# A change to a kernel

A Trainium2 kernel in raw Bass. Each change is traced through the code before it is run; then its result is given, and at the end why.

## The inputs

From the reference program:

~~~python
D_MODEL = 1024
BATCH = 1
SEQ = 512
DEPTH = 1
CHUNK = 64
EPS = 1e-6
FFN_DIM = 2816
GLA_HEADS = 4
GLA_DK = D_MODEL // 2
GLA_DV = D_MODEL
GLA_HK = GLA_DK // GLA_HEADS
GLA_HV = GLA_DV // GLA_HEADS
GLA_GK_RANK = 16
GLA_GATE_NORM = 16.0
SSM_D_INNER = 2 * D_MODEL
SSM_HEADDIM = 64
SSM_HEADS = SSM_D_INNER // SSM_HEADDIM
SSM_GROUPS = 8
SSM_HPG = SSM_HEADS // SSM_GROUPS
SSM_DSTATE = 128
SSM_CONV = 4
SSM_CONV_DIM = SSM_D_INNER + 2 * SSM_GROUPS * SSM_DSTATE
ATT_HEADS = 16
ATT_HD = D_MODEL // ATT_HEADS
ATT_W = ATT_HEADS * ATT_HD
ATT_LEFT_CHUNKS = 8
ATT_MAX_REL = 256
N_BRANCH = 3
IN_SIZES = (GLA_DK, GLA_DK, GLA_DV, GLA_DV, GLA_GK_RANK, SSM_D_INNER, SSM_CONV_DIM, SSM_HEADS, ATT_W, ATT_W, ATT_W, N_BRANCH * D_MODEL)
N_IN = sum(IN_SIZES)
kernel_name = 'hybrid_gla_ssd_chunkattn_macaron'
F32 = jnp.float32
~~~

The reference program's inputs, by name, type and shape:

~~~text
x: float32 [1, 512, 1024]
ffn1_norm: float32 [1, 1024]
ffn1_w_gate: float32 [1, 1024, 2816]
ffn1_w_up: float32 [1, 1024, 2816]
ffn1_w_down: float32 [1, 2816, 1024]
mix_norm: float32 [1, 1024]
w_in: float32 [1, 1024, 15408]
gla_w_gk: float32 [1, 16, 512]
gla_b_gk: float32 [1, 512]
gla_norm: float32 [1, 256]
ssm_conv_w: float32 [1, 4, 4096]
ssm_conv_b: float32 [1, 4096]
ssm_dt_bias: float32 [1, 32]
ssm_A_log: float32 [1, 32]
ssm_D: float32 [1, 32]
ssm_norm: float32 [1, 2048]
attn_rel_bias: float32 [1, 513, 16]
gate_bias: float32 [1, 3072]
w_branch_gla: float32 [1, 1024, 1024]
w_branch_ssm: float32 [1, 2048, 1024]
w_branch_attn: float32 [1, 1024, 1024]
w_out: float32 [1, 1024, 1024]
ffn2_norm: float32 [1, 1024]
ffn2_w_gate: float32 [1, 1024, 2816]
ffn2_w_up: float32 [1, 1024, 2816]
ffn2_w_down: float32 [1, 2816, 1024]
final_norm: float32 [1024]
~~~

## The kernel

This version passes the check below. Parts that the changes do not touch are left out, as marked.

~~~python
from contextlib import ExitStack
import numpy as np
import concourse.bass as bass
from concourse import mybir
F32 = mybir.dt.float32
F32R = mybir.dt.float32r
ALU = mybir.AluOpType
ACT = mybir.ActivationFunctionType
P = 128
T = 512
D = 1024
KT = D // P
FFN = 2816
FT = FFN // P
TT = T // P
# ... lines 16 to 18 left out
NG = 8
HPG = 4
HS = NG * HPG
# ... lines 22 to 35 left out
N_MERGE1 = N_SSM + 6 * NG
# ... lines 37 to 45 left out
W_MERGE1 = W_SSM + 6 * NG
# ... lines 47 to 52 left out
C_ALOG = C_GRP + 6 * NG
# ... lines 54 to 75 left out
ROUND = {
    "scalar": {
        "conv_begun": 4, "conv_tanh": 4, "x_copied": 1, "b_copied": 1, "decay_exp": 1, "z_tanh": 2,
        "ssm_squares": 4, "ssm_scaled_act": 2, "ssm_hi": 2,
        "gla_exp": 1, "gla_kt_copied": 1, "gla_r_tanh": 2, "gla_squares": 4, "gla_hi": 2,
        "att_qk_hi": 4, "att_p": 4, "att_pt_a": 4, "att_hi": 2,
# ... lines 82 to 93 stand in the diff
        "gla_a_done": 1, "gla_kt_turned": 1, "gla_u_done": 2, "gla_o_done": 1, "gla_turned": 1,
        "att_s": 2, "att_s_mid": 2, "att_turned": 4, "att_pv": 2,
    },
}
PER = {name: k for sems in ROUND.values() for name, k in sems.items()}
def after(name, r, j=0):
    return PER[name] * (r + 1) + j + 1
def last(name, r):
    return PER[name] * (r + 1) + PER[name] if not isinstance(r, int) or r >= 0 else PER[name]
def build(nc, a, out):
    ctx = ExitStack()
    with ctx:
        def sb(name, shape, dt=F32, stack=None):
            return (stack or ctx).enter_context(nc.sbuf_tensor(name, shape, dt))
        h = sb("h", [P, KT, T])
        r = ExitStack()
        UH = sb("UH", [P, KT, T], F32R, r)
        UL = sb("UL", [P, KT, T], F32R, r)
        r.close()
        r = ExitStack()
        GH = sb("GH", [P, KT, T], F32R, r)
        GL = sb("GL", [P, KT, T], F32R, r)
# ... lines 116 to 122 stand in the diff
        WH01 = sb("WH01", [P, 2 * SLAB + TM_LATER], F32R)
        causal = sb("causal", [P, CH])
        half_gate_bias = sb("half_gate_bias", [P, 3 * KT])
        sb("gap0", [P, 112 - CH - 3 * KT])
# ... lines 127 to 143 left out
        late = ExitStack()
# ... lines 145 to 149 left out
        late.close()
# ... lines 151 to 153 left out
        early = ExitStack()
# ... lines 155 to 159 left out
        early.close()
        early = ExitStack()
        sb("first_gate", [P, T], F32, early)
        cum_rows = sb("cum_rows", [P, 2 * T], F32, early)
        early.close()
# ... lines 165 to 167 left out
        r = ExitStack()
        acc = sb("acc", [P, T], F32, r)
        sq = sb("sq", [P, 4, T], F32, r)
        HH = sb("HH", [P, FT, T], F32R, r)
        HL = sb("HL", [P, FT, T], F32R, r)
        hid = sb("hid", [P, RING, T], F32, r)
        r.close()
# ... lines 175 to 180 stand in the diff
        SL = sb("SL", [P, 2 * NG, T], F32R, r)
        w = ExitStack()
        XT = sb("XT", [P, 2, T], F32, w)
        BT = sb("BT", [P, T], F32, w)
# ... lines 185 to 188 left out
        prep = ExitStack()
        dtv = sb("dtv", [P, T], F32, prep)
        dtw = sb("dtw", [P, 6, P], F32, prep)
        prep.close()
        XDT = sb("XDT", [P, TT, 256], F32, w)
        XTE = sb("XTE", [P, TT, 256], F32, w)
        prep = ExitStack()
        un = sb("un", [P, KT, T], F32, prep)
        prep.close()
        XD = sb("XD", [P, TT, 256], F32, w)
        BK = sb("BK", [P, TT, P], F32, w)
        prep = ExitStack()
        cum_turned = sb("cum_turned", [P, P], F32, prep)
        prep.close()
# ... lines 203 to 206 left out
        Y = sb("Y", [P, TT, 256], F32, w)
# ... lines 208 to 211 left out
        w.close()
        r.close()
        r = ExitStack()
        w = ExitStack()
# ... lines 216 to 225 left out
        w.close()
# ... lines 227 to 229 left out
        w = ExitStack()
# ... lines 231 to 239 left out
        w.close()
        w = ExitStack()
# ... lines 242 to 248 left out
        w.close()
        w = ExitStack()
        MH = sb("MH", [P, KT, T], F32R, w)
        ML = sb("ML", [P, KT, T], F32R, w)
        w.close()
        r.close()
# ... lines 255 to 257 left out
        I34 = ctx.enter_context(nc.psum_tensor("I34", [P, 2 * T], F32))
        kept_rows = nc.dram_tensor("kept_rows", (2, TT * HS, CH), F32, kind="Internal").ap()
        sems = {}
        def sem(name):
            sems[name] = ctx.enter_context(nc.semaphore(name))
            return sems[name]
        slab_landed = [sem(f"slab_landed{s}") for s in range(RING)]
        split_hi, split_lo, slab_done = sem("split_hi"), sem("split_lo"), sem("slab_done")
        g_free = [sem(f"g_free{s}") for s in range(3)]
        gate_scaled, gate_ready, gate_rms, hid_ready, hh_ready, hl_ready = (
            sem("gate_scaled"), sem("gate_ready"), sem("gate_rms"), sem("hid_ready"), sem("hh_ready"), sem("hl_ready"))
        h_updated, squared, acc_updated = sem("h_updated"), sem("squared"), sem("acc_updated")
        acc_clear = sem("acc_clear")
        norm_sums, norm_var, norm_rstd, norm_bc = (
            sem("norm_sums"), sem("norm_var"), sem("norm_rstd"), sem("norm_bc"))
        ut_ready, uh_ready, ul_ready = sem("ut_ready"), sem("uh_ready"), sem("ul_ready")
        rms_ready, raw_taps, z_scaled, z_gated = (
            sem("rms_ready"), sem("raw_taps"), sem("z_scaled"), sem("z_gated"))
        x_landed = [sem(f"x_landed{m}") for m in range(KT)]
        first_landed, first_hi, first_lo, second_hi = (
# ... lines 278 to 284 stand in the diff
        dt_act, dt_dve, dt_pe = sem("dt_act"), sem("dt_dve"), sem("dt_pe")
        rows_turned, rows_copied, rows_kept, rows_landed, decay_bounded = (
            sem("rows_turned"), sem("rows_copied"), sem("rows_kept"), sem("rows_landed"), sem("decay_bounded"))
        gk_act, gk_dve, gk_pe, gk_pool = sem("gk_act"), sem("gk_dve"), sem("gk_pe"), sem("gk_pool")
        bias_landed = [sem(f"bias_landed{s}") for s in range(2)]
        bias_masked = sem("bias_masked")
        taps = sem("taps")
        for group in ROUND.values():
            for name in group:
                sem(name)
        def inc(ins, name):
            return ins.then_inc(sems[name], 1)
        HID0, GATE0, RES0 = 2, 1, 2
        def token_major(n):
            for base, rounds, places in ((N_SSM, NG, (4, 5)), (N_GLA, HG, (1, 2, 4, 5)), (N_ATT, NQ, (4, 5))):
# ... lines 300 to 305 left out
        def update(c):
            bank, k = c % 2, c // 2 % 2
            return (I01, I34)[c // 4][:, bank * T + k * 256:bank * T + (k + 1) * 256]
# ... lines 309 to 315 left out
        def head_psum(e, col, width):
            if col < 2 * T:
                return (I01, I34)[e][:, col:col + width]
# ... lines 319 to 321 left out
        def _(sp):
            slabs = a["slabs"]
            def load(n):
                sp.dma_start(RAW[:, n.slot:n.slot + 1, :],
                             slabs[bass.ds(n.value, 1)].rearrange("s p c -> p s c")
                             ).then_inc(slab_landed[n.slot], 16)
            sp.dma_start(cst[:, 0:C_CONV], a["cst"][:, 0:C_CONV]).then_inc(cst_landed, 16)
            cut = FIRST_PIECE * P
            sp.dma_start(RAW[:, 0, 0:cut], slabs[0, :, 0:cut]).then_inc(first_landed, 16)
            sp.dma_start(RAW[:, 0, cut:SLAB], slabs[0, :, cut:SLAB]).then_inc(slab_landed[0], 16)
            for m in range(X_BY_ACT, KT):
                sp.dma_start(h[:, m, :], a["x"][:, m, :]).then_inc(x_landed[m], 16)
            load(At(1))
            sp.wait_ge(x_landed[KT - 1], 16)
            load(At(2))
            sp.dma_start(cst[:, C_CONV:], a["cst"][:, C_CONV:]).then_inc(cst_rest, 16)
            sp.wait_ge(consts, N_CONSTS)
            for k in range(3):
                sp.dma_start(wgk_raw[32 * k:32 * k + 16, :], a["wgk"]).then_inc(wgk_landed, 16)
            def next_load(n):
                sp.wait_ge(split_lo, n.value - (RING - 1))
                load(n)
            def loads(begin, end):
# ... lines 345 to 347 left out
                with sp.Fori(whole, end // RING) as i:
                    for j in range(RING):
                        next_load(At(j, i, RING))
                for n in range(end // RING * RING, end):
# ... lines 352 to 361 stand in the diff
            next_load(At(ahead))
            move_y(0, (2, 3))
            with sp.Fori(0, NG - 2) as i:
# ... lines 365 to 369 left out
            loads(ahead + 6 * (NG - 2) + 1, N_SLABS)
            for m in range(0, KT, 2):
                sp.wait_ge(out_ready, m + 2)
                sp.dma_start(out[:, m:m + 2, HALVES[0]], h[:, m:m + 2, HALVES[0]]).then_inc(stored, 16)
            for m in range(1, KT, 2):
                sp.wait_ge(out_ready, KT + m + 1)
                sp.dma_start(out[:, m, HALVES[1]], h[:, m, HALVES[1]]).then_inc(stored, 16)
        @block.gpsimd
        def _(pool):
# ... lines 379 to 403 left out
                pool.wait_ge(norm_var, 4 + half_no)
                cols = slice(2 * half_no, 2 * half_no + 2)
                nc.gpsimd.tensor_tensor(rstd4[:, cols], var4[:, cols], minus_half[:, cols], ALU.pow).then_inc(norm_rstd, 1)
# ... lines 407 to 412 stand in the diff
                pool.wait_ge(sems["ssm_scaled_act"], last("ssm_scaled_act", g - 1))
                inc(nc.gpsimd.tensor_tensor(var4[:, 0:TT], ss4[:], four_eps[:], ALU.add), "ssm_var")
                pool.wait_ge(sems["ssm_var"], after("ssm_var", g))
                inc(nc.gpsimd.tensor_tensor(rstd4[:, 0:TT], var4[:, 0:TT], minus_half[:, 0:TT], ALU.pow), "ssm_rstd")
            def gla(hd):
                pool.wait_ge(sems["gla_var"], after("gla_var", hd))
                inc(nc.gpsimd.tensor_tensor(rstd4[:, 0:TT], var4[:, 0:TT], minus_half[:, 0:TT], ALU.pow), "gla_rstd")
            def ffn(f):
# ... lines 421 to 424 left out
                with pool.Fori(0, FT // 3) as i:
# ... lines 426 to 430 left out
            pool.wait_ge(wgk_split, 1)
            nc.gpsimd.tensor_tensor(WGK[32:64, :], wgk_raw[32:64, :], WGK[32:64, :].bitcast(F32),
                                    ALU.subtract).then_inc(wgk_split, 1)
# ... lines 434 to 443 stand in the diff
            for hd in range(HG - 1):
                gla(hd)
            k_last = At(W_GLA + 6 * (HG - 1) + 3)
# ... lines 447 to 455 left out
        def _(pe):
# ... lines 457 to 659 left out
            def ssm_turn(g):
                pe.wait_ge(sems["conv_done"], last("conv_done", g))
                pe.wait_ge(sems["ssm_y"], last("ssm_y", g - 1))
# ... lines 663 to 670 left out
            def ssm_cb_u(g):
# ... lines 672 to 683 left out
                pe.wait_ge(sems["ssm_y"], after("ssm_y", g - 1, 0))
# ... lines 685 to 695 left out
            def ssm_inter(g):
                pe.wait_ge(sems["ssm_chain"], last("ssm_chain", g))
                for c in range(NCH):
                    if c == NCH - 2:
                        pe.wait_ge(sems["m_ready"], after("m_ready", g))
# ... lines 701 to 730 left out
            def output_half(n, wn, half_no, thirds=range(3)):
# ... lines 732 to 735 left out
                ins = blocks(G[:, wn.slot, :], n, half_no * KT, half_no * KT + KT, SH, SL, half_no == 0,
# ... lines 737 to 769 left out
            def ssm_turn_back(g):
                turn_back(Y, I34, ("ssm_scaled", "ssm_scaled_act"), g, "ssm_turned")
# ... lines 772 to 774 left out
            with pe.Fori(1, NG - 1) as i:
# ... lines 776 to 778 left out
            g = NG - 1
# ... lines 780 to 782 left out
            pe.wait_ge(sems["ssm_lo"], last("ssm_lo", 3))
# ... lines 784 to 789 left out
            output_half(n + 3, wn + 3, 0)
            need_slab(n + 4)
            pe.wait_ge(sems["ssm_lo"], last("ssm_lo", NG - 2))
            output_part(n + 4, wn + 1, KT, 2 * KT - 2, SH, SL, False, False)
# ... lines 794 to 800 stand in the diff
                dst = (I01[:, 0:T], I01[:, T:], I34[:, 0:T], I34[:, T:])[hd]
                ins = mm(dst, WGK[:, hd * P:(hd + 1) * P], LR[:], start=True, stop=True)
            ins.then_inc(gk_pe, 1)
            output_part(n + 4, wn + 1, 2 * KT - 2, 2 * KT, SH, SL, False, True, KT - 2)
            output_part(n + 5, wn + 3, 2 * KT - 2, 2 * KT, SH, SL, False, True, KT - 2)
            with pe.Fori(0, 2) as i:
# ... lines 807 to 811 left out
            def gla_a(hd):
# ... lines 813 to 819 left out
                for j in range(TT):
                    ins = nc.tensor.transpose(I34[:, j * P:(j + 1) * P], KT_[:, j * P:(j + 1) * P], ident[:])
# ... lines 822 to 851 left out
            for hd in range(HG - 1):
                project(At(N_GLA + 6 * (hd + 1)), At(W_GLA + 6 * (hd + 1)), GLA_KINDS, {
                    0: lambda: gla_a(hd), 1: lambda: gla_u(hd), 4: lambda: gla_o(hd),
                    8: lambda: turn_back(GO, I34, ("gla_o_ready",), hd, "gla_turned")})
# ... lines 856 to 960 left out
        def _(act):
# ... lines 962 to 968 left out
            A = nc.scalar.activation
# ... lines 970 to 976 left out
            def raw_hi(m, stage):
# ... lines 978 to 982 left out
                A(UH[:, bass.ds(m, 1), :].rearrange("p a t -> p (a t)"), h[:, bass.ds(m, 1), :].rearrange("p a t -> p (a t)"),
                  ACT.Copy, scale=cst[:, bass.ds((C_N1, C_NM, C_N2)[k] + m, 1)]).then_inc(uh_ready, 1)
            def square(m, k, slot, wait=True):
# ... lines 986 to 990 left out
                A(sq[:, slot, :], h[:, bass.ds(m, 1), :].rearrange("p a t -> p (a t)"), ACT.Square).then_inc(squared, 1)
# ... lines 992 to 996 left out
            def ffn(f):
# ... lines 998 to 1000 left out
                def tile(ft, n, t, weights=True):
# ... lines 1002 to 1004 left out
                    A(hid[:, t, :], hid[:, t, :], ACT.Silu).then_inc(gate_ready, 1)
# ... lines 1006 to 1021 left out
                def down(m, n, t):
# ... lines 1023 to 1032 left out
                    if f and isinstance(m, int) and m == KT - 1:
                        act.wait_ge(acc_updated, 8 * 3 + m + 1)
                        for half_no in range(2):
                            act.wait_ge(h_updated, RES0 + 16 + KT + half_no)
                            cols = HALVES[half_no]
                            A(sq[:, t, cols], h[:, m, cols], ACT.Square).then_inc(squared, 1)
# ... lines 1039 to 1045 left out
            def dt_exp():
                act.wait_ge(cst_rest, 16)
                act.wait_ge(dt_dve, DT_ABS)
                A(dtw[:, 2, :], dtw[:, 1, :], ACT.Exp, scale=-1.0).then_inc(dt_act, 1)
                A(minus_a[:], cst[:, C_ALOG:C_ALOG + HS], ACT.Exp).then_inc(dt_act, 1)
# ... lines 1051 to 1062 left out
            def decays_bound(g):
                act.wait_ge(sems["seg_ready"], after("seg_ready", g))
                A(M[:], M[:], ACT.Relu, scale=-1.0).then_inc(decay_bounded, 1)
# ... lines 1066 to 1068 left out
            def decay_exps():
                act.wait_ge(dt_pe, 2)
                flat = SC[:].rearrange("p r h -> p (r h)")
                nc.scalar.copy(flat[:, 24 * HS:28 * HS], I34[:, 0:128]).then_inc(dt_act, 1)
                A(flat[:, 12 * HS:16 * HS], I34[:, 0:128], ACT.Exp).then_inc(dt_act, 1)
                A(flat[:, 8 * HS:12 * HS], I34[:, 128:256], ACT.Exp).then_inc(dt_act, 1)
                for odd, src in enumerate((I34[:, 256:384], I34[:, T:T + 128])):
                    A(SC[:, 16 + odd:24:2, :], src.rearrange("p (c h) -> p c h", h=HS), ACT.Exp).then_inc(dt_act, 1)
            def conv_begin(p, t, n, wn, weights=True):
# ... lines 1078 to 1083 left out
                act.wait_ge(sems["conv_done"], after("conv_done", p, t - 2))
# ... lines 1085 to 1104 left out
            def z_tanh(p, n, wn):
                act.wait_ge(slab_done, n.value + 2)
                act.wait_ge(sems["conv_done"], last("conv_done", p))
# ... lines 1108 to 1110 left out
            def ssm_copy_exp(g, n=None):
                act.wait_ge(sems["xb_turned"], after("xb_turned", g))
                act.wait_ge(sems["ssm_y"], last("ssm_y", g - 1))
                act.wait_ge(sems["group_norm"], after("group_norm", g))
                for rr in range(HPG):
                    ins = A(XD[:, :, rr * CH:(rr + 1) * CH],
                            I01[:].rearrange("p (j c) -> p j c", j=TT)[:, :, rr * CH:(rr + 1) * CH], ACT.Copy,
                            scale=ggrp[:, 2 + rr:3 + rr])
# ... lines 1119 to 1123 left out
            def squares(src, dump, dst, name, g, scale=1.0):
                for j in range(TT):
                    act.wait_ge(sems[name], after(name, g, j - 1))
                    inc(A(dump[:], src(j), ACT.Square, scale=scale, accum_out=dst[:, j:j + 1]), name)
            def ssm_squares(g):
                act.wait_ge(sems["ssm_y"], last("ssm_y", g))
                act.wait_ge(sems["ssm_chain"], last("ssm_chain", g))
                squares(lambda j: Y[:, j, :], ssm_dump, ss4, "ssm_squares", g, 1.0 / 16)
            def ssm_scale(g):
                act.wait_ge(sems["ssm_rstd"], last("ssm_rstd", g))
                for j in range(TT // 2):
                    inc(A(Y[:, j, :], Y[:, j, :], ACT.Copy, scale=rstd4[:, j:j + 1]), "ssm_scaled_act")
            def evict_hi(src, dstH, k0, scale, turned, g, name):
                act.wait_ge(sems[turned], last(turned, g))
                for f in range(2):
                    inc(A(dstH[:, bass.ds(k0 + f, 1), :].rearrange("p a t -> p (a t)"), src[:, f * T:(f + 1) * T],
                          ACT.Copy, scale=scale[f]), name)
            ssm_norm_cols = [ggrp[:, f:f + 1] for f in range(2)]
            gla_norm_cols = [cst[:, C_GN + f:C_GN + f + 1] for f in range(2)]
            def gate_tanh(wn, slot, n, col):
                act.wait_ge(slab_done, n.value + 1)
                A(gate_th[:, slot, :], G[:, wn.slot, :], ACT.Tanh, bias=half_gate_bias[:, bass.ds(col, 1)],
                  scale=0.5).then_inc(g_free[wn.slot], 1)
# ... lines 1147 to 1176 left out
            def ssm_first():
# ... lines 1178 to 1193 left out
                rows_load(0)
                raw_z(n + 4, wn + 4)
                conv_begin(1, 0, n + 6, wn + 6, False)
                ssm_copy_exp(0, n + 8)
# ... lines 1198 to 1210 stand in the diff
                for f in range(2):
                    inc(A(SH[:, 2 * NG - 2 + f, :], I34[:, f * T:(f + 1) * T], ACT.Copy, scale=ssm_norm_cols[f]), "ssm_hi")
            def ssm_round(p, n, wn, inner, not_last=True):
                first = isinstance(p, int) and p == 1
                for t in range(4):
                    if first and t == 0:
                        hi(n + 3)
                    else:
                        conv_begin(p, t, n + t, wn + t, t > 0)
                    if t == 0 and not first:
                        ssm_copy_exp(inner, n + 3)
                    if first and t == 1:
# ... lines 1223 to 1231 stand in the diff
                decays_bound(p)
                if not_last:
                    rows_load(p + 1)
                z_tanh(p, n + 4, wn + 4)
# ... lines 1236 to 1239 left out
            with act.Fori(0, NG - 3) as i:
                ssm_round(i + 2, At(N_SSM + 12, i, 6), At(W_SSM + 12, i, 6), i + 1)
            ssm_round(NG - 1, At(N_SSM + 6 * (NG - 1)), At(W_SSM + 6 * (NG - 1)), NG - 2, False)
            g = NG - 1
            n, wn = At(N_MERGE1), At(W_MERGE1)
            gate_tanh(wn, 0, n, KT)
            hi(n + 3)
# ... lines 1247 to 1254 stand in the diff
            for s in (6, 7, 8):
                hi(n + s)
            act.preload_act_table_set("natural_log_exp_and_others")
            for hd in range(HG):
                act.wait_ge(gk_dve, 2 * (hd + 1))
                A(EX[:, hd, :], EX[:, hd, :], ACT.Exp, scale=-1.0).then_inc(gk_act, 1)
                act.wait_ge(gk_act, 2 * hd + 1)
                A(EX[:, hd, :], EX[:, hd, :], ACT.Ln, bias=1.0).then_inc(gk_act, 1)
# ... lines 1263 to 1271 left out
            def gla_exps(p):
                act.wait_ge(sems["gla_t"], last("gla_t", p))
                A(EX[:, 0, :], TB[:, 0, :], ACT.Exp, scale=1 / GATE_NORM)
                A(EX[:, 1, :], TB[:, 0, :], ACT.Exp, scale=-1 / GATE_NORM)
                A(EX[:, 2, :], BB[:, p, :], ACT.Exp, scale=1 / GATE_NORM)
                A(EX[:, 3, :], TB[:, 1, :], ACT.Exp, scale=1 / GATE_NORM)
                act.wait_ge(sems["gla_chain"], last("gla_chain", p - 1))
                b_last = BB[:, p, :].rearrange("p (c t) -> p c t", t=CH)[:, :, CH - 1]
                inc(A(EL[:], b_last, ACT.Exp, scale=1 / GATE_NORM), "gla_exp")
            def gla_proj(p, n, wn, inner):
# ... lines 1282 to 1285 left out
                if inner is not None:
                    act.wait_ge(sems["gla_kt_turned"], after("gla_kt_turned", inner))
                    inc(nc.scalar.copy(KK[:].rearrange("p j c -> p (j c)"), I34[:, 0:T]), "gla_kt_copied")
# ... lines 1289 to 1296 left out
                if inner is not None:
                    gla_squares(inner)
# ... lines 1299 to 1301 left out
                for s in range(2):
                    inc(A(GTH[:, s, :], G[:, (wn + 4 + s).slot, :], ACT.Tanh, scale=0.5), "gla_r_tanh")
                hi(n + 7)
                hi(n + 8)
                if inner is not None:
                    evict_hi(I34, GH, 2 * inner, gla_norm_cols, "gla_turned", inner, "gla_hi")
# ... lines 1308 to 1320 left out
            def att_out(q, t, n, wn):
# ... lines 1322 to 1324 left out
                inc(A((AQH, AKH)[kind][:, f, :], G[:, (wn + t).slot, :], ACT.Copy, scale=(ATT_SCALE, 1.0)[kind]),
# ... lines 1326 to 1365 left out
            def merge2_part(nt, kind, n, wn, ahead=True):
# ... lines 1367 to 1370 left out
                if kind == 3:
                    act.wait_ge(m_final, nt + 1)
                    A(MH[:, bass.ds(nt, 1), :].rearrange("p a t -> p (a t)"),
                      merged[:, bass.ds(nt, 1), :].rearrange("p a t -> p (a t)"), ACT.Copy,
                      scale=0.5).then_inc(mh_ready, 1)
# ... lines 1376 to 1418 left out
        def _(dve):
# ... lines 1420 to 1426 left out
            def tile_of(ap, k):
                return ap[:, bass.ds(k, 1), :].rearrange("p a t -> p (a t)")
            def lo(n):
# ... lines 1430 to 1432 left out
                V.tensor_tensor(slab(WL, n), RAW[:, n.slot, :], slab(WH, n).bitcast(F32),
                                ALU.subtract).then_inc(split_lo, 1)
# ... lines 1435 to 1441 left out
            def raw_lo(m, stage):
                dve.wait_ge(uh_ready, 8 * stage + m + 1)
                col = (C_N1, C_NM, None, C_N2)[stage]
                V.scalar_tensor_tensor(tile_of(UL, m), tile_of(h, m), cst[:, bass.ds(col + m, 1)],
                                       tile_of(UH, m).bitcast(F32), ALU.mult, ALU.subtract).then_inc(ul_ready, 1)
# ... lines 1447 to 1449 left out
            def take_rms(k):
                dve.wait_ge(norm_bc, k + 1)
                V.tensor_copy(rms[:], I34[:, 0:T]).then_inc(rms_ready, 1)
# ... lines 1453 to 1476 left out
            def ffn(f):
                n0, nd = (N_FFN1, N_DOWN1) if f == 0 else (N_FFN2, N_DOWN2)
                def tile(ft, n, t):
                    first = isinstance(ft, int) and ft == 0
# ... lines 1481 to 1499 left out
                    V.tensor_tensor(tile_of(HL, ft), hid[:, t, :], tile_of(HH, ft).bitcast(F32),
                                    ALU.subtract).then_inc(hl_ready, 1)
# ... lines 1502 to 1579 left out
            def norm_mixer():
# ... lines 1581 to 1583 left out
                def scaled_lo(m):
                    dve.wait_ge(uh_ready, 16 + m + 1)
                    V.tensor_tensor(NL[:, m, :], un[:, m, :], NH[:, m, :].bitcast(F32),
                                    ALU.subtract).then_inc(ul_ready, 1)
# ... lines 1588 to 1617 left out
                V.tensor_tensor(LR[64:LR_ROWS, :], dtv[64:LR_ROWS, :], LR[64:LR_ROWS, :].bitcast(F32),
                                ALU.subtract).then_inc(lr_ready, 1)
                for m in range(4, KT):
                    scaled_lo(m)
            def conv_consts(p):
                dve.wait_ge(sems["conv_begun"], last("conv_begun", p - 1))
                inc(V.tensor_scalar(gconv[:, 0:20], cst[:, bass.ds(C_CONV + 20 * p, 20)], 0.5, None, ALU.mult), "conv_const")
                dve.wait_ge(sems["conv_const"], after("conv_const", p))
            def group_scalars(g):
                inc(V.tensor_copy(gsc[:], SC[:, 0:24, bass.ds(HPG * g, HPG)]), "group_const")
                dve.wait_ge(sems["group_const"], after("group_const", g))
            def decay_logs(g):
                dve.wait_ge(rows_landed, 32 * (g + 1))
                dve.wait_ge(sems["intra_done"], last("intra_done", g - 1))
                inc(V.tensor_tensor(M[:], cum_rows[:].rearrange("p (j r t) -> p j r t", j=TT, t=CH),
                                    bc(SC[:, 24:28, bass.ds(HPG * g, HPG)], CH), ALU.subtract), "seg_ready")
            def group_norm(g):
                dve.wait_ge(sems["x_copied"], last("x_copied", g - 1))
                inc(V.tensor_copy(ggrp[:, 2:6], cst[:, bass.ds(C_GRP + 6 * g + 2, 4)]), "group_norm")
            def group_gain(g):
# ... lines 1638 to 1660 stand in the diff
            def conv_taps(p, t, n, wn, taps_back=(1, 2, 3)):
                raw = isinstance(p, int) and p == 0
                cv, src = CV[:, t % 2, :], raw_x(t) if raw else G[:, wn.slot, :]
                dve.wait_ge(sems["conv_begun"], after("conv_begun", p, t))
# ... lines 1665 to 1674 left out
            def conv_silu(p, t):
# ... lines 1676 to 1682 left out
                inc(V.scalar_tensor_tensor(dst, TH[:, t % 2, :], 1.0, CV[:, t % 2, :], ALU.add, ALU.mult), "conv_done")
# ... lines 1684 to 1704 left out
            def ssm_m(g):
                dve.wait_ge(sems["cb_masked"], after("cb_masked", g))
                dve.wait_ge(sems["decay_exp"], after("decay_exp", g))
                inc(V.tensor_tensor(M[:], M[:], CBM[:].unsqueeze(2).to_broadcast([P, TT, HPG, CH]), ALU.mult),
                    "m_ready")
            def ssm_chain(g):
# ... lines 1711 to 1713 left out
                for c in range(7):
                    u = update(c)
                    dve.wait_ge(sems["u_done"], after("u_done", g, 0 if c < 4 else 1))
                    if c == 0:
                        inc(V.tensor_copy(SS[:, 1, :], u), "ssm_chain")
                        k += 1
                    else:
                        dve.wait_ge(sems["ssm_chain"], after("ssm_chain", g, k - 1))
                        inc(V.tensor_tensor(heads(ST[:]), heads(SS[:, c, :]), bc(gsc[:, 16 + c, :], CH), ALU.mult),
                            "ssm_chain")
                        k += 1
                        dve.wait_ge(sems["ssm_chain"], after("ssm_chain", g, k - 1))
                        inc(V.tensor_tensor(SS[:, c + 1, :], ST[:], u, ALU.add), "ssm_chain")
                        k += 1
                assert k == PER["ssm_chain"]
            def ssm_y(g):
                dve.wait_ge(sems["inter_done"], after("inter_done", g))
                if not isinstance(g, int) or g > 0:
                    dve.wait_ge(y_blocks, g)
                yf = Y[:].rearrange("p j c -> p (j c)")
                inc(V.tensor_tensor(heads(yf), heads(I34[:]), rows(3), ALU.mult), "ssm_y")
                dve.wait_ge(sems["ssm_y"], after("ssm_y", g, 0))
                dve.wait_ge(sems["intra_done"], after("intra_done", g))
                inc(V.tensor_tensor(yf, yf, I01[:], ALU.add), "ssm_y")
                dve.wait_ge(sems["ssm_y"], after("ssm_y", g, 1))
                dve.wait_ge(sems["x_copied"], after("x_copied", g))
                inc(V.tensor_tensor(yf, yf, XD[:].rearrange("p j c -> p (j c)"), ALU.add), "ssm_y")
                dve.wait_ge(sems["ssm_y"], after("ssm_y", g, 2))
                inc(V.tensor_tensor(yf, yf, ZS[:].rearrange("p j c -> p (j c)"), ALU.mult), "ssm_y")
            def ssm_scale(g):
                dve.wait_ge(sems["ssm_rstd"], last("ssm_rstd", g))
                for j in range(TT // 2, TT):
                    inc(V.tensor_scalar(Y[:, j, :], Y[:, j, :], rstd4[:, j:j + 1], None, ALU.mult), "ssm_scaled")
            def evict_lo(src, dH, dL, k0, scale, hi_name, g, name):
                for f in range(2):
                    dve.wait_ge(sems[hi_name], after(hi_name, g, f))
                    inc(V.scalar_tensor_tensor(tile_of(dL, k0 + f), src[:, f * T:(f + 1) * T], scale[f],
                                               tile_of(dH, k0 + f).bitcast(F32), ALU.mult, ALU.subtract), name)
# ... lines 1752 to 1757 left out
            def merge2_part(nt, kind, n, wn, gate_wn):
# ... lines 1759 to 1765 left out
                if kind == 3:
                    dve.wait_ge(mh_ready, nt + 1)
                    V.scalar_tensor_tensor(tile_of(ML, nt), tile_of(merged, nt), 0.5, tile_of(MH, nt).bitcast(F32),
                                           ALU.mult, ALU.subtract).then_inc(ml_ready, 1)
# ... lines 1770 to 1780 left out
            V.tensor_tensor(slab(WL, At(0))[:, 0:cut], RAW[:, 0, 0:cut], slab(WH, At(0))[:, 0:cut].bitcast(F32),
                            ALU.subtract).then_inc(first_lo, 1)
            raw_lo(1, 0)
            dve.wait_ge(split_hi, 1)
            V.tensor_tensor(slab(WL, At(0))[:, cut:SLAB], RAW[:, 0, cut:SLAB], slab(WH, At(0))[:, cut:SLAB].bitcast(F32),
                            ALU.subtract).then_inc(split_lo, 1)
# ... lines 1787 to 1798 left out
            def ssm_first():
# ... lines 1800 to 1807 left out
                group_gain(0)
# ... lines 1809 to 1814 left out
            def first_z():
                for s in range(2):
                    z = ZS[:, 2 * s:2 * s + 2, :]
                    dve.wait_ge(sems["z_tanh"], after("z_tanh", 0, s))
                    V.scalar_tensor_tensor(z, Y[:, 2 * s:2 * s + 2, :], 1.0, z, ALU.add, ALU.mult).then_inc(z_gated, 1)
                dve.wait_ge(z_gated, 2)
            def ssm_round(p, n, wn, inner):
                first = isinstance(p, int)
                if not first:
                    conv_consts(p)
                    group_norm(inner)
                for t in range(4):
                    if t == 2 and first:
                        lo(n + 5)
                    if t == 1 and first:
                        ssm_cb(inner)
                        ssm_chain(inner)
                    if t or not first:
                        conv_taps(p, t, n + t, wn + t)
                    if t == 1 and first:
                        ssm_m(inner)
                    if t == 0 and not first:
                        ssm_x(inner)
                    if t != 2 or not first:
                        lo(n + t + 3)
                    if t == 1 and not first:
                        ssm_cb(inner)
                        ssm_chain(inner)
                        ssm_m(inner)
                    if t == 2 and first:
                        first_z()
                        ssm_y(inner)
                    conv_silu(p, t)
                    if t == 0 and first:
                        decay_logs(0)
                    if t == 2 and not first:
                        ssm_y(inner)
                if first:
                    ssm_scale(inner)
                decay_logs(p)
                if not first:
                    ssm_scale(inner)
                turn_y(inner)
                z_silu(p, wn + 4)
                lo(n + 7)
# ... lines 1860 to 1866 stand in the diff
            ssm_first()
            ssm_round(1, At(N_SSM + 6), At(W_SSM + 6), 0)
            with dve.Fori(0, NG - 2) as i:
# ... lines 1870 to 1872 left out
            g = NG - 1
# ... lines 1874 to 1877 left out
            ssm_cb(g)
            ssm_chain(g)
            ssm_m(g)
# ... lines 1881 to 1887 stand in the diff
            lo(n + 6)
            take_output(wn + 1, wn, n + 4, 0, 0)
            lo(n + 7)
# ... lines 1891 to 1893 left out
            for hd in range(HG):
                src = (I01[:, 0:T], I01[:, T:], I34[:, 0:T], I34[:, T:])[hd]
# ... lines 1896 to 1909 left out
            for hd in range(HG):
                dve.wait_ge(gk_act, 2 * hd + 2)
                V.scalar_tensor_tensor(TB[:, hd % 2, :], BB[:, hd, :], 0.0, EX[:, hd, :], ALU.min,
                                       ALU.subtract).then_inc(gk_dve, 1)
# ... lines 1914 to 1921 left out
            def gla_proj(p, n, wn, inner):
                dve.wait_ge(sems["gla_exp"], last("gla_exp", p - 1))
                b3 = chunks(BB[:, p, :])
                inc(V.tensor_tensor(chunks(TB[:, 0, :]), b3, bc(b3[:, :, CH // 2], CH), ALU.subtract), "gla_t")
                inc(V.tensor_tensor(chunks(TB[:, 1, :]), bc(b3[:, :, CH - 1], CH), b3, ALU.subtract), "gla_t")
                lo(n + 3)
                if inner is not None:
                    gla_a_chain(inner)
# ... lines 1930 to 1937 left out
                if inner is not None:
                    gla_out(inner)
# ... lines 1940 to 1952 left out
                if inner is not None:
                    evict_lo(I34, GH, GL, 2 * inner, gla_norm_cols, "gla_hi", inner, "gla_lo")
# ... lines 1955 to 1965 left out
            def gla_out(hd):
                dve.wait_ge(sems["gla_squares"], last("gla_squares", hd))
                inc(V.tensor_scalar(var4[:, 0:TT], gss4[:], 4.0 / 256, 4 * EPS, ALU.mult, ALU.add), "gla_var")
                dve.wait_ge(sems["gla_rstd"], last("gla_rstd", hd))
# ... lines 1970 to 1975 left out
            def att_score(q, f, e):
# ... lines 1977 to 1981 left out
                for i in (3, 2, 0, 1):
                    o, wd = P_OFF[i], (i + 1) * P
                    inc(V.tensor_tensor_reduce(out=PR[:, e, o:o + wd], in0=head_psum(e, o, wd), in1=bias[:, e, T - wd:T],
                                               scale=1.0, scalar=-3.0e38, op0=ALU.add, op1=ALU.max,
# ... lines 1986 to 2007 left out
            def att_qk_lo(q, t):
# ... lines 2009 to 2012 left out
                V.scalar_tensor_tensor((AQL, AKL)[kind][:, f, :], G[:, wn.slot, :], (ATT_SCALE, 1.0)[kind],
                                       (AQH, AKH)[kind][:, f, :].bitcast(F32), ALU.mult,
                                       ALU.subtract).then_inc(g_free[wn.slot], 1)
# ... lines 2016 to 2074 left out
def score_order():
    starts = []
    for e, tiles in enumerate(((3, 2, 1, 0), (1, 3, 2, 0))):
        at = 0
# ... lines 2079 to 2082 left out
    return tuple((e, i, which) for at, e, i, which in sorted(starts, key=lambda s: s[:2]))
# ... lines 2084 to 2099 left out
    return np.concatenate(parts, axis=1).reshape(-1, P, SLAB)
# ... lines 2101 to 2106 left out
    for at in (0, 32, 64):
# ... lines 2108 to 2171 left out
~~~

## The check

Each version is built for the chip and then run in the instruction-level simulator with its race detector on. The run must end, and the outputs must be finite and agree with the reference within bounds. A version can fail by a data race, a semaphore race, a deadlock, NaN or inf, wrong values, a read of memory that it has not written, or a refusal by the build. The simulator fills memory that was never written with NaN and refuses most reads of bytes that still belong to an earlier tile.

## Change 1, to the kernel above

~~~diff
--- before.py
+++ after.py
@@ -82,12 +82,12 @@
     },
     "vector": {
         "conv_const": 1, "group_const": 1, "group_norm": 1, "group_gain": 1, "seg_ready": 1, "xdt_ready": 1, "xte_ready": 1, "cb_masked": 1,
-        "m_ready": 1, "conv_done": 4, "ssm_chain": 13, "ssm_y": 4, "ssm_scaled": 2, "ssm_lo": 2,
+        "m_ready": 1, "conv_done": 4, "ssm_chain": 13, "ssm_y": 4, "ssm_scaled": 2,
         "gla_t": 2, "gla_qh": 1, "gla_qt": 1, "gla_kh": 1, "gla_a_masked": 1, "gla_chain": 7, "gla_var": 1,
         "gla_o_ready": 4, "gla_lo": 2,
         "att_scored": 16, "att_neg": 4, "att_recip": 4, "att_scaled": 16, "att_pt_b": 6, "att_lo": 2,
     },
-    "gpsimd": {"ssm_var": 1, "ssm_rstd": 1, "gla_rstd": 1},
+    "gpsimd": {"ssm_lo": 2, "ssm_var": 1, "ssm_rstd": 1, "gla_rstd": 1},
     "tensor": {
         "xb_turned": 1, "cb_done": 1, "u_done": 2, "intra_done": 1, "inter_done": 1,
         "ssm_turned": 1,
@@ -116,7 +116,7 @@
         r.close()
         r = ExitStack()
         sb("y_turned_at", [P, 2 * NG - 4, T], F32, r)
-        y_turned = sb("y_turned", [P, 2 * TT, P], F32, r)
+        y_turned = sb("y_turned", [P, 4, 2 * TT, 32], F32, r)
         r.close()
         SH = sb("SH", [P, 2 * NG, T], F32R)
         RAW = sb("RAW", [P, RING, SLAB])
@@ -175,6 +175,10 @@
         NH = sb("NH", [P, KT, T], F32R)
         NL = sb("NL", [P, KT, T], F32R)
         r = ExitStack()
+        w = ExitStack()
+        sb("y_rows_at", [P, 2 * NG - 4, T], F32, w)
+        y_rows = sb("y_rows", [P, 4, 2 * TT, 32], F32, w)
+        w.close()
         w = ExitStack()
         SU = sb("SU", [P, 2 * NG, T], F32, w)
         w.close()
@@ -278,7 +282,8 @@
             sem("first_landed"), sem("first_hi"), sem("first_lo"), sem("second_hi"))
         cst_landed, cst_rest, wgk_landed, wgk_split, lr_split = (
             sem("cst_landed"), sem("cst_rest"), sem("wgk_landed"), sem("wgk_split"), sem("lr_split"))
-        y_blocks, y_moved = sem("y_blocks"), sem("y_moved")
+        y_blocks, y_moved, y_scaled, ssm_lo_end = (
+            sem("y_blocks"), sem("y_moved"), sem("y_scaled"), sem("ssm_lo_end"))
         consts, half_bias, lr_ready = sem("consts"), sem("half_bias"), sem("lr_ready")
         m_sum, m_final, mh_ready, ml_ready = sem("m_sum"), sem("m_final"), sem("mh_ready"), sem("ml_ready")
         out_ready, stored, last_done = sem("out_ready"), sem("stored"), sem("last_done")
@@ -352,10 +357,11 @@
                     next_load(At(n))
             def move_y(g, parts):
                 sp.wait_ge(y_blocks, g + 1)
+                if parts[0] == 0 and (not isinstance(g, int) or g > 0):
+                    sp.wait_ge(y_scaled, 2 * g)
                 for b in parts:
                     for q in range(4):
-                        sp.dma_start(SU[32 * q:32 * q + 32, bass.ds(2 * g, 2), :].rearrange("p f (j c) -> p (f j) c", c=P)[:, :, 32 * b:32 * b + 32],
-                                     y_turned[32 * b:32 * b + 32, :, 32 * q:32 * q + 32]).then_inc(y_moved, 16)
+                        sp.dma_start(y_rows[32 * q:32 * q + 32, b], y_turned[32 * b:32 * b + 32, q]).then_inc(y_moved, 16)
             ahead = N_SSM + 16
             loads(RING, ahead)
             move_y(0, (0, 1))
@@ -407,6 +413,11 @@
             def norm(k):
                 pool.wait_ge(norm_var, k + 1)
                 nc.gpsimd.tensor_tensor(rstd4[:, 0:TT], var4[:, 0:TT], minus_half[:, 0:TT], ALU.pow).then_inc(norm_rstd, 1)
+            def ssm_lo(g, at=0):
+                pool.wait_ge(sems["ssm_hi"], last("ssm_hi", g))
+                pair = bass.ds(2 * g, 2)
+                ins = nc.gpsimd.tensor_tensor(SL[:, pair, :], SU[:, bass.ds(2 * (g + at), 2), :], SH[:, pair, :].bitcast(F32), ALU.subtract)
+                ins.then_inc(sems["ssm_lo"], 2)
             def ssm(g):
                 pool.wait_ge(sems["ssm_squares"], last("ssm_squares", g))
                 pool.wait_ge(sems["ssm_scaled"], last("ssm_scaled", g - 1))
@@ -434,10 +445,13 @@
             pool.wait_ge(wgk_split, 2)
             ffn(0)
             norm(1)
-            with pool.Fori(0, NG - 1) as i:
+            ssm(0)
+            with pool.Fori(1, NG - 1) as i:
+                ssm_lo(i - 1)
                 ssm(i)
+            ssm_lo(NG - 2, 1)
             ssm(NG - 1)
-            pool.wait_ge(sems["ssm_lo"], last("ssm_lo", NG - 1))
+            pool.wait_ge(ssm_lo_end, 2)
             nc.gpsimd.memset(RM[:], 1.0).then_inc(gk_pool, 1)
             pool.wait_ge(gk_pool, 1)
             nc.gpsimd.memset(RM[:].rearrange("p (c t) -> p c t", t=CH)[:, :, 0:1], 0.0).then_inc(gk_pool, 1)
@@ -794,7 +808,7 @@
             ssm_turn_back(g)
             need_slab(n + 5)
             output_part(n + 5, wn + 3, KT, 2 * KT - 2, SH, SL, False, False)
-            pe.wait_ge(sems["ssm_lo"], last("ssm_lo", NG - 1))
+            pe.wait_ge(ssm_lo_end, 2)
             pe.wait_ge(lr_ready, 1)
             pe.wait_ge(wgk_split, 2)
             for hd in range(HG):
@@ -1198,13 +1212,16 @@
                 for s in range(2):
                     act.wait_ge(z_scaled, 2 * s + 2)
                     inc(A(Y[:, 2 * s:2 * s + 2, :], ZS[:, 2 * s:2 * s + 2, :], ACT.Tanh, scale=0.5), "z_tanh")
-            def ssm_hi(g):
+            def ssm_hi(g, at=0):
                 act.wait_ge(sems["group_gain"], after("group_gain", g))
                 act.wait_ge(y_moved, 256 * (g + 1))
                 for f in range(2):
-                    inc(A(SH[:, bass.ds(2 * g + f, 1), :].rearrange("p a t -> p (a t)"),
-                          SU[:, bass.ds(2 * g + f, 1), :].rearrange("p a t -> p (a t)"),
-                          ACT.Copy, scale=ssm_norm_cols[f]), "ssm_hi")
+                    A(SU[:, bass.ds(2 * (g + at) + f, 1), :].rearrange("p a (j b c) -> p (a j) b c", b=4, c=32),
+                      y_rows[:, :, TT * f:TT * f + TT, :].rearrange("p b j c -> p j b c"),
+                      ACT.Copy, scale=ssm_norm_cols[f]).then_inc(y_scaled, 1)
+                act.wait_ge(y_scaled, 2 * g + 2)
+                for f in range(2):
+                    inc(A(SH[:, bass.ds(2 * g + f, 1), :], SU[:, bass.ds(2 * (g + at) + f, 1), :], ACT.Copy), "ssm_hi")
             def ssm_hi_last():
                 act.wait_ge(sems["group_gain"], after("group_gain", NG - 1))
                 act.wait_ge(sems["ssm_turned"], last("ssm_turned", 0))
@@ -1223,9 +1240,9 @@
                         decays_bound(0)
                         rows_load(1)
                         decays(0)
+                    if t == 2 and not first:
+                        ssm_hi(inner - 1)
                     if t == 3:
-                        if not first:
-                            ssm_hi(inner - 1)
                         ssm_squares(inner)
                     conv_tanh(p, t, wn + t)
                 ssm_scale(inner)
@@ -1247,8 +1264,8 @@
             ssm_copy_exp(g)
             hi(n + 4)
             gate_tanh(wn + 2, 1, n + 2, KT + 1)
+            ssm_hi(g - 1, 1)
             hi(n + 5)
-            ssm_hi(g - 1)
             ssm_squares(g)
             ssm_scale(g)
             ssm_hi_last()
@@ -1638,23 +1655,22 @@
                 dve.wait_ge(sems["ssm_hi"], last("ssm_hi", g - 1))
                 dve.wait_ge(sems["ssm_lo"], last("ssm_lo", g - 1))
                 inc(V.tensor_copy(ggrp[:, 0:2], cst[:, bass.ds(C_GRP + 6 * g, 2)]), "group_gain")
-            def ssm_lo(g):
-                dve.wait_ge(sems["group_gain"], after("group_gain", g))
-                dve.wait_ge(y_moved, 256 * (g + 1))
-                for f in range(2):
-                    dve.wait_ge(sems["ssm_hi"], after("ssm_hi", g, f))
-                    inc(V.scalar_tensor_tensor(tile_of(SL, 2 * g + f), tile_of(SU, 2 * g + f), ssm_norm_cols[f],
-                                               tile_of(SH, 2 * g + f).bitcast(F32), ALU.mult, ALU.subtract), "ssm_lo")
             def ssm_lo_last():
                 dve.wait_ge(sems["group_gain"], after("group_gain", NG - 1))
-                evict_lo(I34, SH, SL, 2 * NG - 2, ssm_norm_cols, "ssm_hi", NG - 1, "ssm_lo")
+                dve.wait_ge(sems["ssm_lo"], last("ssm_lo", NG - 2))
+                for f in range(2):
+                    dve.wait_ge(sems["ssm_hi"], after("ssm_hi", NG - 1, f))
+                    V.scalar_tensor_tensor(SL[:, 2 * NG - 2 + f, :], I34[:, f * T:(f + 1) * T], ssm_norm_cols[f],
+                                           SH[:, 2 * NG - 2 + f, :].bitcast(F32), ALU.mult,
+                                           ALU.subtract).then_inc(ssm_lo_end, 1)
             def turn_y(g):
                 dve.wait_ge(sems["ssm_scaled"], last("ssm_scaled", g))
                 dve.wait_ge(sems["ssm_scaled_act"], last("ssm_scaled_act", g))
                 if not isinstance(g, int) or g > 0:
                     dve.wait_ge(y_moved, 256 * g)
                 for f in range(2):
-                    ins = V.transpose(y_turned[:, TT * f:TT * f + TT, :], Y[:, :, f * P:(f + 1) * P])
+                    ins = V.transpose(y_turned[:, :, TT * f:TT * f + TT, :].rearrange("p q j c -> p j q c"),
+                                      Y[:, :, f * P:(f + 1) * P].rearrange("p j (q c) -> p j q c", c=32))
                 ins.then_inc(y_blocks, 1)
             taps_n = [0]
             taps_base = [0]
@@ -1860,7 +1876,6 @@
                 group_scalars(p)
                 lo(n + 8)
                 if not first:
-                    ssm_lo(inner - 1)
                     group_gain(inner)
             ssm_norm_cols = [ggrp[:, f:f + 1] for f in range(2)]
             gla_norm_cols = [cst[:, C_GN + f:C_GN + f + 1] for f in range(2)]
@@ -1881,7 +1896,6 @@
             lo(n + 4)
             ssm_y(g)
             lo(n + 5)
-            ssm_lo(g - 1)
             group_gain(g)
             ssm_scale(g)
             ssm_lo_last()
~~~

### Trace

1. The diff, in order.
- ROUND moves `ssm_lo` (2) from "vector" to "gpsimd".
- `y_turned` becomes [P,4,8,32]. `y_rows` of that shape is added at slots 12 and 13 of the area where `SU` and `SL` both start.
- Semaphores `y_scaled` and `ssm_lo_end` are added.
- `move_y` copies `y_turned` to `y_rows` and gains a `y_scaled` wait.
- Pool gains `ssm_lo(g, at)`, a peeled loop and a wait on `ssm_lo_end`. PE swaps one wait to `ssm_lo_end`.
- ACT `ssm_hi` scales `y_rows` into `SU`, then copies to `SH`. It moves from t==3 to t==2, and in the tail from after to before `hi(n + 5)`.
- DVE loses `ssm_lo`, gains a new `ssm_lo_last`, and `turn_y` uses 4-D views.

2. Space and aliasing. `y_turned` stays at 4·8·32 = 1024 floats = 2T. `y_rows` is also 2T, after 12T of filler, inside the 16T of `SL`. The `w` stack closes, then `SU` (16T) opens and closes, then `SL` opens at the same base. Nothing grows. In T units from NH, y_rows is 16+12 = 28 and 29. HL begins at 1+4+22 = 27, so y_rows covers HL tiles 1 and 2. Those belong to the first feed-forward. `turn_y(0)` consumes SSM results built from the later mixer norm, so the DMA behind `y_blocks` comes after that use, as it did for the old SU slots 0 and 1 (HH tiles 11 and 12).

3. Is the data movement still the same permutation? The DVE transpose works on 32×32 blocks: `y_turned[32b+c, q, fj, t] = Y[32b+t, j, 128f+32q+c]`. The DMA gives `y_rows[32q+c, b, fj, t]`. ACT reads "p b j c -> p j b c" and writes SU column 128j+32b+t on partition 32q+c. The old path put the same value at `SU[32q.., fj, 32b..]`. Example q=1, b=2, f=1, j=3: partition 32+c, tile f=1, columns 448 to 479 in both. Shapes are [P,4,4,32] on both sides of the transpose and of the ACT copy, with three free dims. DVE keeps runs of 32, so no block is cut. The Trainium skill describes 32×32 blocks in SBUF and names no dim count that forbids this.

4. Slots by round. g=0: SU 0,1 written by ACT, SH 0,1, then SL 0,1 in place by Pool with an identical pattern. g=5: slots 10,11. g=6: `ssm_hi(g - 1, 1)` writes SU 14,15 while reading y_rows in 12,13, and Pool `ssm_lo(NG - 2, 1)` reads SU `ds(14,2)` and writes SL 12,13. Can Pool overwrite y_rows before ACT has read it? ACT waits `y_scaled, 2 * g + 2` = 14 before its SH copies, and Pool waits `last("ssm_hi", 6)`. That closes it. SH 12,13 overlay y_turned; ACT has waited `y_moved` 256·7, the last move, and no turn_y(7) exists.

5. SL 14,15 hold the scaled values of g=6 until Pool reads them. `ssm_lo_last` waits `last("ssm_lo", NG - 2)` before writing them. It also waits each `ssm_hi` of round 7 before reading I34, so the two readers of that PSUM bank are ordered as before.

6. Semaphore counts. `last(name, r)` is PER·(r+2), so group semaphores start primed at PER; the priming lines are left out, but they go by ROUND, which was changed. Pool adds 2 per round for g=0..6: 2 + 14 = 16 = `last("ssm_lo", 6)`. Round 7 uses `ssm_lo_end`, two DVE increments, awaited at 2 by PE and Pool. `last("ssm_lo", 3)` = 10 is reached after g=3. The skill overview lists compute semaphores as stepping by 1; whether `then_inc(..., 2)` is refused is not shown, and no waiter needs the odd value.

7. `y_moved`: 4 parts × 4 q × 16 = 256 per round. `y_scaled`: 2 per round, so `move_y(g)` waits 2g, exactly the end of g−1. At g=1 it needs 2, from ACT `ssm_hi(0)` in round 2. At g=6 it needs 12, from `ssm_hi(5)` in round 7. Parts (2,3) follow parts (0,1) on SP after that wait. Thus y_rows is not overwritten while ACT reads it. `turn_y(g)` still waits 256·g before reusing y_turned.

8. Could the order deadlock? Round p, inner=p−1. ACT at t==2 waits for group_gain(p−2) and y_moved of p−2. DVE did turn_y(p−2) and group_gain(p−2) at the end of round p−1. For p=2, `group_gain(0)` comes from `ssm_first`. DVE `group_gain(inner)` waits ssm_hi(inner−1) from t==2 and Pool ssm_lo(inner−1), which waits only on ssm_hi. Pool then does ssm(inner), whose squares ACT issues at t==3. ACT's `ssm_scale` follows. No cycle.

9. SP could hold the moves behind slab loads. Its loop body is partly left out; the bounds suggest six loads per round, so the load before parts (2,3) of g is slab N_SSM+16+6g, and it needs the split RING slabs earlier. For g=6 that slab is N_MERGE1+4, so it needs a split at most at n+4−RING, before `hi(n + 5)`. Placing ssm_hi(6) ahead of `hi(n + 5)` therefore blocks no load it depends on. DVE `lo(n + 5)` waits for ACT, which waits on neither it nor the later `group_gain(7)`.

10. Pool trips: `ssm(0)`, then i=1..6 giving ssm_lo(0..5) and ssm(1..6), then ssm_lo(6), ssm(7). All eight and all seven are covered. ACT rounds p=2..7 give ssm_hi(0..5), and the tail gives 6.

11. The removed DVE waits were on group_gain, y_moved and ssm_hi. `group_gain` keeps both ssm_hi and ssm_lo, `turn_y` keeps y_moved, and ggrp columns 0 and 1 are not rewritten before ACT has used them; Pool does not read them.

12. Operand legality. Pool touches SBUF only, with shape [P,2,T] for all operands and an F32R output as WGK already has. ACT scaling then rounding, and Pool subtracting, give SH + SL equal to the scaled value to fp32 accuracy. DMA slices are [32,8,32] on both sides, with partitions from dim 0 only.

13. Weighing: no fault follows from the printed lines. The riskiest new access is Pool's write of SL 12,13 over y_rows with the g=6 values parked in 14,15. It closes through the `y_scaled` wait, the `ssm_hi` wait and the `ssm_lo` wait in `ssm_lo_last`. Remaining doubt lies with the 4-D transpose views, the increment of 2 and the unseen SP loop. The forecast is a pass.

Verdict before the run: it passes the check (chance of passing: 80 in 100).

### Result

The version passed the check. It also gave the right result on a Trainium2 chip.

## Why change 1 passed

A near version read memory that it had not written, or went out of bounds:

~~~text
RuntimeError: Attempt to read data for sbuf tensor SH (id: 13) accessed memory that's potentially conflicting with
  - y_turned (line 107, 
~~~

From that version to this one (the hunks that bear on the fault; 3 others are left out):

~~~diff
--- before.py
+++ after.py
@@ -116,6 +116,6 @@
         r.close()
         r = ExitStack()
+        sb("y_turned_at", [P, 2 * NG - 4, T], F32, r)
         y_turned = sb("y_turned", [P, 4, 2 * TT, 32], F32, r)
-        y_rows = sb("y_rows", [P, 4, 2 * TT, 32], F32, r)
         r.close()
         SH = sb("SH", [P, 2 * NG, T], F32R)
@@ -176,4 +176,8 @@
         NL = sb("NL", [P, KT, T], F32R)
         r = ExitStack()
+        w = ExitStack()
+        sb("y_rows_at", [P, 2 * NG - 4, T], F32, w)
+        y_rows = sb("y_rows", [P, 4, 2 * TT, 32], F32, w)
+        w.close()
         w = ExitStack()
         SU = sb("SU", [P, 2 * NG, T], F32, w)
@@ -1207,14 +1213,14 @@
                     act.wait_ge(z_scaled, 2 * s + 2)
                     inc(A(Y[:, 2 * s:2 * s + 2, :], ZS[:, 2 * s:2 * s + 2, :], ACT.Tanh, scale=0.5), "z_tanh")
-            def ssm_hi(g):
+            def ssm_hi(g, at=0):
                 act.wait_ge(sems["group_gain"], after("group_gain", g))
                 act.wait_ge(y_moved, 256 * (g + 1))
                 for f in range(2):
-                    A(SU[:, bass.ds(2 * g + f, 1), :].rearrange("p a (j b c) -> p (a j) b c", b=4, c=32),
+                    A(SU[:, bass.ds(2 * (g + at) + f, 1), :].rearrange("p a (j b c) -> p (a j) b c", b=4, c=32),
                       y_rows[:, :, TT * f:TT * f + TT, :].rearrange("p b j c -> p j b c"),
                       ACT.Copy, scale=ssm_norm_cols[f]).then_inc(y_scaled, 1)
                 act.wait_ge(y_scaled, 2 * g + 2)
                 for f in range(2):
-                    inc(A(SH[:, bass.ds(2 * g + f, 1), :], SU[:, bass.ds(2 * g + f, 1), :], ACT.Copy), "ssm_hi")
+                    inc(A(SH[:, bass.ds(2 * g + f, 1), :], SU[:, bass.ds(2 * (g + at) + f, 1), :], ACT.Copy), "ssm_hi")
             def ssm_hi_last():
                 act.wait_ge(sems["group_gain"], after("group_gain", NG - 1))
@@ -1259,5 +1265,5 @@
             hi(n + 4)
             gate_tanh(wn + 2, 1, n + 2, KT + 1)
-            ssm_hi(g - 1)
+            ssm_hi(g - 1, 1)
             hi(n + 5)
             ssm_squares(g)
~~~

The easiest place to break was the reuse of `SH` bytes by `y_turned`. The filler `sb("y_turned_at", [P, 2 * NG - 4, T], F32, r)` puts `y_turned` on `SH` slots 12 and 13. `ssm_hi(0)` to `ssm_hi(5)` write slots 0 to 11. Only `ssm_hi(g - 1, 1)`, with g - 1 = 6, writes 12 and 13, after `act.wait_ge(y_moved, 256 * (g + 1))` has reached 1792: all seven rounds have been moved out.

The near version had no filler there, so `y_turned` lay on `SH` slots 0 and 1 and `y_rows` on 2 and 3. `ssm_hi(0)` filled slots 0 and 1 in round 2, and `turn_y(1)` wrote them again at the end of that round, before the merge had read them. Its message names a read of `SH` conflicting with `y_turned`; which reader met it is not printed, likely a PE matmul.

`y_rows` now lies on `SL`/`SU` slots 12 and 13, so round 6 needs another place for its scaled values: `ssm_hi(g - 1, 1)` puts them in 14 and 15. The deciding rule comes from the code and the message: bytes shared by two tensors must have no live value when the other writes.

The trace in hindsight. Step 4 decided it: it runs the slots by round, finds `SH` 12 and 13 over `y_turned`, and closes that with `y_moved` at 256·7 = 1792. Step 2 places `y_rows` at 28 and 29, recounted as 16 + 12. Step 6's 2 + 14 = 16 and step 7's 12 at g=6 also recount. 

Step 6 rested on left-out priming, step 9 on a left-out SP loop ("the bounds suggest six loads per round"), and step 4's claim that no `turn_y(7)` exists on a partly left-out tail. The pass settles the doubts of step 13: the build takes the 4-D transpose views and the increment of 2, and the SP loop does not deadlock. The chip run also gave the right result.

To carry over. When scratch is laid over slots of a tensor that fills round by round and is read later, find the first round that writes those slots and check that the scratch's last use is awaited before it. Scratch under early slots that is reused every round destroys finished values.
